# A change to a kernel

A Trainium2 kernel in Tile for eight cores. Each change is traced through the code before it is run; then its result is given, and at the end why.

## The inputs

From the reference program:

~~~python
D_MODEL = 1024
BATCH = 1
SEQ = 2048
DEPTH = 1
PLE_DIM = 256
RW_HEADS = 8
RW_HEAD = 64
RW_DIM = RW_HEADS * RW_HEAD
RW_DECAY_LORA = 64
RW_A_LORA = 64
RW_GATE_LORA = 128
RW_GN_EPS = 64e-5
HG_HEADS = 4
HG_EXPAND = 128
HG_HEAD_V = 128
HG_KDIM = HG_HEADS * HG_EXPAND
HG_VDIM = HG_HEADS * HG_HEAD_V
HG_CHUNK = 64
N_BRANCH = 2
C_R = 0
C_K = C_R + RW_DIM
C_V = C_K + RW_DIM
C_WD = C_V + RW_DIM
C_AD = C_WD + RW_DECAY_LORA
C_GD = C_AD + RW_A_LORA
C_RW_END = C_GD + RW_GATE_LORA
C_Q = C_RW_END
C_F = C_Q + HG_KDIM
C_I = C_F + HG_KDIM
C_OG = C_I + HG_VDIM
C_GATE = C_OG + HG_VDIM
N_IN = C_GATE + N_BRANCH * D_MODEL
RW_COLS = C_RW_END
N_GROUPS = 4
EXPERTS_PER_GROUP = 8
N_EXPERTS = N_GROUPS * EXPERTS_PER_GROUP
TOP_K = 2
D_EXPERT = 512
MOE_BLOCK = 128
LN_EPS = 1e-5
RMS_EPS = 1e-6
DEEPNORM_ALPHA = (2 * DEPTH) ** 0.25
DEEPNORM_BETA = (8 * DEPTH) ** -0.25
kernel_name = 'hybrid_rwkv7_hgrn2_hmoe_deepnorm'
_first_inputs = setup_float32
~~~

The reference program's inputs, by name, type and shape, before any split over the cores:

~~~text
x: bfloat16 [1, 2048, 1024]
p: bfloat16 [1, 1, 2048, 256]
w_in: bfloat16 [1, 1024, 5888]
rw_mu: bfloat16 [1, 1792]
rw_w0: bfloat16 [1, 512]
rw_w_up: bfloat16 [1, 64, 512]
rw_a0: bfloat16 [1, 512]
rw_a_up: bfloat16 [1, 64, 512]
rw_g_up: bfloat16 [1, 128, 512]
rw_k_k: bfloat16 [1, 512]
rw_k_a: bfloat16 [1, 512]
rw_r_k: bfloat16 [1, 8, 64]
rw_gn_w: bfloat16 [1, 512]
rw_gn_b: bfloat16 [1, 512]
w_a_out: bfloat16 [1, 512, 1024]
hg_lb_logits: bfloat16 [2, 512]
hg_norm_w: bfloat16 [1, 512]
w_b_out: bfloat16 [1, 512, 1024]
w_o: bfloat16 [1, 1024, 1024]
ln1_g: bfloat16 [1, 1024]
ln1_b: bfloat16 [1, 1024]
router_g_w: bfloat16 [1, 1024, 4]
router_g_b: bfloat16 [1, 4]
router_e_w: bfloat16 [1, 1024, 32]
router_e_b: bfloat16 [1, 32]
w1: bfloat16 [1, 32, 1024, 512]
w3: bfloat16 [1, 32, 1024, 512]
w2: bfloat16 [1, 32, 512, 1024]
ln2_g: bfloat16 [1, 1024]
ln2_b: bfloat16 [1, 1024]
w_pe: bfloat16 [1, 256, 1024]
w_pg: bfloat16 [1, 1024, 1024]
~~~

## The kernel

This version passes the check below. Parts that the changes do not touch are left out, as marked.

~~~python
# ... lines 1 to 6 stand in the diff
U32 = mybir.dt.uint32
I32 = mybir.dt.int32
AF = mybir.ActivationFunctionType
OP = mybir.AluOpType
AX = mybir.AxisListType
LIFE = {
    "xo2": (6, 6), "bo": (3, 3),
    "cmat": (3, 5),
    "hlf": (1, 4), "hd0": (2, 3), "hd32": (2, 3), "hd64": (2, 3), "hd3": (2, 4), "hexp": (2, 3), "rmh": (2, 4), "KD": (2, 4), "QD": (2, 4), "KI": (2, 4),  "L1": (2, 4), "L2": (2, 4),
    "prT": (0, 9), "omT": (0, 9), "hpT": (0, 9), "hmask": (0, 9), "pmask": (0, 9), "pidf": (0, 9), "rmask": (0, 5),
    "xT0": (0, 1), "xT1": (0, 1), "lor": (0, 1), "wr": (0, 1), "wh": (0, 1), "wup": (0, 1), "gup": (0, 1),
    "rkA": (1, 1), "rkB": (1, 1), "hsg": (1, 2), "r_r": (1, 3), "r_k": (1, 2), "sw": (1, 2), "aa": (1, 2),
    "k2": (1, 3),
    "E1": (1, 4), "AR": (1, 4), "Bt": (1, 3), "Kt": (1, 3),
    "Vu": (1, 4), "Bu": (2, 4), "Ku": (2, 4), "Au": (2, 4),
    "NM": (3, 4), "KM": (3, 4), "M1": (3, 4), "X32": (3, 4), "YL": (4, 5),
    "ln2_g": (8, 9), "ln2_b": (8, 9), "wpg": (8, 9), "wpe": (8, 9), "x1f": (6, 9), "meta": (6, 9), "mr": (6, 7),
    "wlist": (7, 8), "gidx": (7, 8), "sidx": (7, 8),
    "wa": (4, 6),
    "wb": (4, 6),
    "wo": (4, 6),
    "ln1_g": (4, 6),
    "ln1_b": (4, 6),
# ... lines 30 to 32 left out
    "xoT": (0, 3),
    "zb": (0, 5),
    "io8": (0, 7),
    "pb4": (0, 7),
    "ltri": (0, 7),
    "rm16": (0, 7),
    "io128": (0, 7),
    "tokid": (0, 7),
    "iop": (0, 7),
    "iot": (0, 7),
    "lneps": (0, 9),
    "geps": (0, 5),
    "hepsb": (0, 5),
    "nmask": (0, 5),
    "r_v": (1, 3),
    "gg": (1, 3),
    "rk": (1, 3),
    "rkw": (1, 3),
    "x1h": (6, 9),
# ... lines 52 to 57 stand in the diff
    "w1_0": (6, 8),
    "w1_1": (6, 8),
    "w3_0": (6, 8),
    "w3_1": (6, 8),
    "w2_0": (6, 8),
    "w2_1": (6, 8),
    "w1_2": (7, 8),
    "w3_2": (7, 8),
    "w2_2": (7, 8),
    "w1_3": (7, 8),
    "w3_3": (7, 8),
    "w2_3": (7, 8),
}
G8 = [list(range(8))]
A8 = ("core_a", "core_b", "hbm")
ALPHA = 2.0 ** 0.25
C0 = float(np.exp(-0.5))
CAP = 192
C_R, C_K, C_V, C_WD, C_GD, C_Q, C_F, C_I, C_OG, C_GATE = (
# ... lines 77 to 96 left out
def kernel(tc, ins, outs):
    nc = tc.nc
    pid = nc.partition_id()
    out = outs[0]
    V, A, PE, GP = nc.vector, nc.scalar, nc.tensor, nc.gpsimd
    def dbg(name, ap, dtype=None):
        if DEBUG:
            t = nc.dram_tensor("dbg_" + name, list(ap.shape), ap.dtype)
            nc.sync.dma_start(t[tuple(slice(None) for _ in ap.shape)], ap)
# ... lines 106 to 124 left out
    head64 = pid * 64
    hd = pid % 4
    sh_ = pid // 4
# ... lines 128 to 130 left out
    def collect(outap, inap, **kw):
        with tc.collective(replica_groups=G8, shared_outs=[outap], sems=1) as cc:
            (r,) = cc.sems
            inc = cc.remote_dma_broadcast_einops(outap, inap, remote_sem=r, **kw)
            cc.wait_inc(r, inc, acquire=[outap])
    from contextlib import ExitStack
    with ExitStack() as root:
        pp = root.enter_context(tc.sbuf_pool(name="persist", bufs=1))
        psp = root.enter_context(tc.psum_pool(name="ps", bufs=1))
        placed, cache = [], {}
        LIM = 188 * 1024
        def T(name, shape, dt, a, b, bufs=1, tag=None):
            key = "%s_%d_%d" % (tag or name, a, b)
            sz = {F32: 4, U32: 4, I32: 4}.get(dt, 2)
            for d in shape[1:]:
                sz *= d
            sz = (sz + 31) // 32 * 32
            if key not in cache:
                need, off = sz * bufs, 0
                busy = sorted((o, o + z) for (o, z, p, q) in placed if not (q < a or p > b))
                for (o, e) in busy:
                    if off + need <= o:
                        break
                    off = max(off, e)
                if off + need > LIM:
                    print("MEMFAIL", name, off, need, a, b, [sum(z for (o, z, p, q) in placed if p <= f <= q) for f in range(10)])
                    for nm, (o, z) in sorted(cache.items(), key=lambda t: t[1]):
                        print("   ", nm, o, z)
                assert off + need <= LIM
                placed.append((off, need, a, b))
                cache[key] = (off, sz)
            off, sz0 = cache[key]
            assert sz <= sz0, (name, sz, sz0)
            return pp.tile(shape, dt, name=name, tag=key, bufs=bufs, offset=off)
        def ps(dtype=F32, n=512, tag="ps", bufs=6):
            return psp.tile([128, n], dtype, tag=tag, bufs=bufs, name=tag)
        ident = T("ident", [128, 128], BF, 0, 9)
        ones = T("ones", [128, 128], BF, 0, 9)
        V.memset(ones[:], 1.0)
        GP.affine_select(out=ident[:], in_=ones[:], pattern=[[-1, 128]], compare_op=OP.is_equal,
                         fill=0.0, base=0, channel_multiplier=1)
        ident16 = T("ident16", [128, 128], F16, 0, 9)
        V.tensor_copy(ident16[:], ident[:])
        bones = T("bones", [128, 128], BF, 0, 9)
# ... lines 175 to 177 left out
        mones = T("mones", [128, 64], BF, 0, 9)
        V.memset(mones[:], -1.0)
        msku = T("msku", [128, 2, 64], BF, 0, 9)
        mskm = T("mskm", [128, 64], BF, 0, 9)
        for h in range(2):
            s = slice(h * 64, h * 64 + 64)
            GP.affine_select(out=msku[s, 0, :], in_=mones[s, :], pattern=[[1, 64]], compare_op=OP.is_gt,
                             fill=0.0, base=0, channel_multiplier=-1)
            GP.affine_select(out=msku[s, 1, :], in_=ones[s, 0:64], pattern=[[1, 64]], compare_op=OP.is_ge,
                             fill=0.0, base=0, channel_multiplier=-1)
            GP.affine_select(out=mskm[s, :], in_=mones[s, :], pattern=[[-1, 64]], compare_op=OP.is_gt,
                             fill=0.0, base=0, channel_multiplier=1)
        mskh = T("mskh", [128, 128], BF, 0, 9)
        GP.affine_select(out=mskh[:], in_=ones[:], pattern=[[1, 128]], compare_op=OP.is_ge,
                         fill=0.0, base=0, channel_multiplier=-1)
        xo = T("xo", [128, 2, 1024], BF, 0, 0)
        nc.sync.dma_start(xo[:], x_d[bass.ds(pid * 256, 256), :].rearrange("(n p) d -> p n d", p=128))
        po = T("po", [128, 2, 256], BF, 8, 9)
        gates = T("gates", [128, 2, 2048], F16, 2, 6)
        merged = T("merged", [128, 2, 1024], BF, 6, 6)
        ya_r = T("ya_r", [128, 8, 128], BF, 5, 6)
        yb_r = T("yb_r", [128, 8, 256], BF, 4, 6)
        ph = [0, 0]
        class Mem:
            def tile(self, shape, dt, name=None, tag=None, bufs=1):
                a, b = LIFE.get(tag or name, tuple(ph))
                return T(name, shape, dt, a, b, bufs, tag)
        mem = Mem()
# ... lines 206 to 211 left out
        prow = (pid * 256 + 2047) % 2048
        nc.sync.dma_start(xp[:], x_d[bass.ds(prow, 1), :])
# ... lines 214 to 216 left out
        def prow64(names, ap, q=nc.scalar):
# ... lines 218 to 220 left out
            for i, m in enumerate(names):
                R_[m] = nr + i
            nr += n
        def prow128(names, ap, q=nc.scalar):
# ... lines 225 to 227 left out
            for i, m in enumerate(names):
# ... lines 229 to 231 left out
        mu3 = ins["rw_mu"][0:1, 0:1536].rearrange("o (i c) -> o i c", c=512)[:, :, bass.ds(head64, 64)]
# ... lines 233 to 248 left out
        for i, off in ((0, C_R), (1, C_K), (3, C_V)):
            nc.sync.dma_start(wr[:, :, i, :], win[:, bass.ds(head64 + off, 64)].rearrange("(k p) f -> p k f", p=128))
# ... lines 251 to 255 left out
        GP.iota(iov[:], pattern=[[1, 8]], base=0, channel_multiplier=0)
        V.tensor_copy(pidf[:], iov[:, bass.ds(pid, 1)])
        V.tensor_scalar(pmask[:], pidf[:], 1.0, None, OP.min)
        pz = ps(BF, 1024)
        for k in range(8):
            PE.transpose(pz[:, k * 2:k * 2 + 1], xp[0:1, k * 128:(k + 1) * 128], ident[0:1, 0:1])
        V.tensor_scalar(xoT[:, 0, :, 0], pz[:, 0:16].rearrange("p (k two) -> p k two", two=2)[:, :, 0], pmask[:], None, OP.mult)
        xT = []
        for n in range(2):
            pt = ps(BF, 1024)
            for k in range(8):
                PE.transpose(pt[:, k * 128:(k + 1) * 128], xo[:, n, k * 128:(k + 1) * 128], ident[:])
# ... lines 268 to 271 left out
            xT.append(pa.tile([128, 8, 8, 129], BF, name="xT%d" % n))
        with tc.collective(replica_groups=G8, shared_outs=[xT[0][:], xT[1][:]], sems=2) as cc:
            incs = [cc.remote_dma_broadcast_einops(xT[n][:], xoT[:, n], remote_sem=cc.sems[n], repeat="R p k t -> S p R k t")
                    for n in range(2)]
            for n in range(2):
                cc.wait_inc(cc.sems[n], incs[n], acquire=[xT[n][:]])
        wh = pa.tile([128, 8, 4, 128], BF, name="wh")
        for i, off in ((1, C_F), (0, C_Q), (2, C_I), (3, C_OG)):
            whl = nc.sync.dma_start(wh[:, :, i, :], win[:, bass.ds(hd * 128 + off, 128)].rearrange("(k p) f -> p k f", p=128))
# ... lines 281 to 288 left out
        for i in range(2):
            pl = ps()
            for k in range(8):
                PE.matmul(pl[:, 0:258], lhsT=wl[:, k, i * 128:(i + 1) * 128], rhs=xoT[:, :, k, :], start=(k == 0), stop=(k == 7))
            pls.append(pl)
        pT = ps(BF, 1024)
        PE.transpose(pT[:, 0:nr], prm[0:nr].rearrange("p a b -> p (a b)"), ident[0:nr, 0:nr])
# ... lines 296 to 307 left out
        for i in range(2):
# ... lines 309 to 311 left out
            V.tensor_scalar(t1[:], pl3[:, :, 0:128], P_("mul%d" % i), None, OP.mult)
            t2 = wk.tile([128, 2, 128], F32, name="lt2", bufs=2)
            V.scalar_tensor_tensor(t2[:], pl3[:, :, 1:129], O_("mul%d" % i), t1[:], OP.mult, OP.add)
# ... lines 315 to 317 left out
            else:
                A.activation(t2[:], t2[:], AF.Tanh, scale=0.5)
                lastlo = V.tensor_scalar(lo[:, 1], t2[:], 0.5, 0.5, OP.mult, OP.add)
        lor = pa.tile([128, 8, 2, 256], BF, name="lor")
        collect(lor[:], lo[:].rearrange("p i h t -> p i (h t)"), repeat="R p i t -> S p R i t")
        io8 = mem.tile([128, 8], F32, name="io8")
        GP.iota(io8[:], pattern=[[1, 8]], base=0, channel_multiplier=0, allow_small_or_imprecise_dtypes=True)
        pidx = mem.tile([128, 8], F32, name="pidx")
        GP.iota(pidx[:], pattern=[[4, 8]], base=0, channel_multiplier=0, allow_small_or_imprecise_dtypes=True)
        pb4 = mem.tile([128, 1], F32, name="pb4")
        V.tensor_copy(pb4[:], pidx[:, bass.ds(pid, 1)])
        ltri = mem.tile([128, 128], BF, name="ltri")
        GP.affine_select(out=ltri[:], in_=ones[:], pattern=[[1, 128]], compare_op=OP.is_gt, fill=0.0, base=0, channel_multiplier=-1)
        rm16 = mem.tile([128, 4, 16], F32, name="rm16")
        V.memset(rm16[:], 1.0)
        V.memset(rm16[:, :, 0:1], 0.0)
        io128 = mem.tile([128, 128], F16, name="io128")
        GP.iota(io128[:], pattern=[[1, 128]], base=0, channel_multiplier=0, allow_small_or_imprecise_dtypes=True)
        tokid = mem.tile([128, 16], F16, name="tokid")
        GP.iota(tokid[:].rearrange("p (r n) -> p r n", n=2), pattern=[[128, 8], [1024, 2]], base=1, channel_multiplier=1, allow_small_or_imprecise_dtypes=True)
        iop = mem.tile([128, 1], F32, name="iop")
        GP.iota(iop[:], pattern=[[0, 1]], base=2049, channel_multiplier=1, allow_small_or_imprecise_dtypes=True)
        iot = mem.tile([128, 2, 2], F32, name="iot")
        GP.iota(iot[:], pattern=[[1024, 2], [128, 2]], base=0, channel_multiplier=1, allow_small_or_imprecise_dtypes=True)
        lneps = mem.tile([128, 2], F32, name="lneps")
        V.memset(lneps[:, 0:1], 4e-5)
        V.memset(lneps[:, 1:2], 1e-5)
        geps = mem.tile([128, 1], F32, name="geps")
        V.memset(geps[:], 64e-5)
        hepsb = mem.tile([128, 1], F32, name="hepsb")
        V.memset(hepsb[:], 1e-6)
        nmask = mem.tile([128, 1], F32, name="nmask")
        V.tensor_scalar(hmask[:], pidf[:], 4.0, None, OP.is_ge)
        V.tensor_scalar(nmask[:], hmask[:], -1.0, 1.0, OP.mult, OP.add)
        zb = mem.tile([128, 1024], BF, name="zb")
        V.memset(zb[:], 0.0)
        ph[:] = [1, 1]
        ms = tc.manual_schedule(engines={mybir.EngineType.PE, mybir.EngineType.DVE, mybir.EngineType.Activation, mybir.EngineType.Pool})
        ms.__enter__()
        def arr(name, dt=BF, tag=None, bufs=1):
            return mem.tile([128, 1024], dt, name=name, tag=tag or name, bufs=bufs)
        CG = ((0, 3), (3, 6), (6, 8))
        r_, k_, v_ = arr("r_r"), arr("r_k"), arr("r_v")
        rkh = [arr("rkA"), arr("rkB")]
        def mix(dst, pq, c0, c1, mu, om):
            n = (c1 - c0) * 129
            pq3 = pq[:, 0:n].rearrange("p (c t) -> p c t", t=129)
            tm = wk.tile([128, 3, 128], F32, name="rtm", bufs=3)
            A.activation(tm[:, 0:c1 - c0, :], pq3[:, :, 0:128], AF.Copy, scale=mu)
            V.scalar_tensor_tensor(dst[:, c0 * 128:c1 * 128].rearrange("p (c t) -> p c t", t=128),
                                   pq3[:, :, 1:129], om, tm[:, 0:c1 - c0, :], OP.mult, OP.add)
        def proj_rk(h):
            for (c0, c1) in CG:
                pq = ps()
# ... lines 372 to 374 left out
            HH = slice(h * 64, h * 64 + 64)
            HO = slice(64 - h * 64, 128 - h * 64)
            nc.sync.dma_start(k_[HH, :], rkh[h][HO, :])
            V.tensor_copy(r_[HH, :], rkh[h][HH, :])
        def proj_v():
            for (c0, c1) in CG:
                pq = ps()
# ... lines 382 to 388 left out
        def lora_up(g, nm):
            cs = slice(g * 512, g * 512 + 512)
            pq = ps()
            for h in range(2):
                hs = slice(h * 64, h * 64 + 64)
                ts = slice(h * 128, h * 128 + 128)
# ... lines 395 to 400 left out
            if nm == "w":
                A.activation(sw[:, cs], pq[:], AF.Tanh, bias=HP_("rw_w0"), scale=0.5)
                V.tensor_scalar(sw[:, cs], sw[:, cs], 0.5, 0.5, OP.mult, OP.add)
            elif nm == "a":
                at_ = mem.tile([128, 512], F32, name="at_", bufs=2)
                A.activation(at_[:], pq[:], AF.Tanh, bias=HP_("rw_a0"), scale=0.5)
# ... lines 407 to 417 left out
        A.activation(ld[:], ld[:], AF.Tanh, scale=0.5)
# ... lines 419 to 429 left out
        def hproj(g, i):
            pq = ps()
            for k in range(8):
                PE.matmul(pq[:], lhsT=wh[:, k, i, :], rhs=xT[g][:, bass.ds(sh_ * 4, 4), k, 1:129], start=(k == 0), stop=(k == 7))
            if i == 1:
                sg = wk.tile([128, 512], F32, name="hsg", bufs=2)
                A.activation(sg[:], pq[:], AF.Tanh, scale=0.5)
                V.tensor_scalar(half(hk, g), r4(sg[:]), noml[:], homl[:], OP.mult, OP.add)
                hsg_[g] = sg
            elif i == 0:
                sq = wk.tile([128, 512], F32, name="hsq", tag="w512", bufs=4)
                A.activation(sq[:], pq[:], AF.Tanh, scale=0.5)
                V.scalar_tensor_tensor(half(hq, g), r4(sq[:]), 1.0, r4(pq[:]), OP.add, OP.mult)
            else:
                A.activation(half(hog, g), r4(pq[:]), AF.Tanh, scale=0.5)
        def hprojv(g):
            pv = ps()
            for n in range(4):
                m = g * 4 + n
                for k in range(8):
                    PE.matmul(pv[:, n * 128:(n + 1) * 128], lhsT=xT[m % 2][:, bass.ds(sh_ * 4 + m // 2, 1), k, 1:129],
                              rhs=wh[:, k, 2, :], start=(k == 0), stop=(k == 7))
            A.copy(hv[:, g * 4:g * 4 + 4, :], pv[:].rearrange("p (n v) -> p n v", n=4))
        def gate(cch):
            wg = wk.tile([128, 8, 256], BF, name="wg", bufs=3)
            after(nc.sync.dma_start(wg[:], win[:, C_GATE + cch * 256:C_GATE + (cch + 1) * 256].rearrange("(k p) f -> p k f", p=128)), lastlo)
            for n in range(2):
                pg = ps()
                for k in range(8):
                    PE.matmul(pg[:, 0:256], lhsT=xoT[:, n, k, 1:129], rhs=wg[:, k, :], start=(k == 0), stop=(k == 7))
                A.activation(gates[:, n, cch * 256:(cch + 1) * 256], pg[:, 0:256], AF.Tanh, scale=0.5)
        def tokmajor(name, src, neg=False, eng="v"):
            o = phR.tile([128, 8, 2, 64], BF, name=name)
            pt = ps(BF, 1024)
            for c in range(8):
                PE.transpose(pt[:, c * 128:(c + 1) * 128], src(c), ident[:])
            if neg:
                A.activation(o[:].rearrange("p c h j -> p (c h j)"), pt[:], AF.Copy, scale=-1.0)
# ... lines 468 to 486 left out
        GP.memset(E1[:, :, 0:1], 1.0)
        Ei = arr("Ei", F32)
        sq = arr("sq", tag="t1")
        A.activation(sq[:], k_[:], AF.Square, scale=P_("rw_k_k"))
        rn = arr("rn", F32)
        lnb = phR.tile([128, 1], F32, name="lnb")
        GP.memset(lnb[:], 10.0 * float(np.log(2.0)))
        for g in range(2):
            cs = slice(g * 512, g * 512 + 512)
            pq = ps()
            PE.matmul(pq[:], lhsT=bones[:], rhs=sq[:, cs], start=True, stop=True)
            V.tensor_scalar(rn[:, cs], pq[:], 1e-24, None, OP.max)
        A.preload_act_table_set("natural_log_exp_and_others")
        A.activation(rn[:], rn[:], AF.Ln, scale=float(2.0 ** 20))
        A.activation(half(hlf, 0), r4(hsg_[0][:]), AF.Ln, scale=homl[:], bias=hlb[:])
        A.activation(rn[:], rn[:], AF.Exp, scale=-0.5, bias=lnb[:])
        A.activation(E1[:, :, 1:65], cum3, AF.Exp, scale=-C0)
        A.activation(Ei[:], cum[:], AF.Exp, scale=C0)
        for i in (1, 0, 3):
            hproj(1, i)
        A.preload_act_table_set("natural_log_exp_and_others")
        A.activation(half(hlf, 1), r4(hsg_[1][:]), AF.Ln, scale=homl[:], bias=hlb[:])
# ... lines 509 to 529 left out
        GP.tensor_mul(q3(Bh), q3(Bt), PC)
        GP.tensor_mul(q3(Kh), q3(Kt), PC)
# ... lines 532 to 539 left out
        def hgrn_pre():
# ... lines 541 to 543 left out
            GP.memset(rmh[:], 1.0)
            GP.memset(rmh[:, :, 0:1], 0.0)
# ... lines 546 to 550 left out
            GP.tensor_sub(df[:].rearrange("p (c t) -> p c t", t=32), hb32, hb32[:, :, 15:16].to_broadcast([128, 32, 32]))
            dl = []
            for t in (32, 64):
# ... lines 554 to 556 left out
                for hf in range(2):
                    GP.tensor_sub(d[:, :, hf, :], h4[:, :, hf, :], h4[:, :, 0, t - 1:t].to_broadcast([128, n, t]))
                dl.append(d)
            d3 = wk.tile([128, 8, 128], F32, name="hd3")
            GP.tensor_sub(d3[:], hb3, hb3[:, :, 127:128].to_broadcast([128, 8, 128]))
            HG.update(hb=hb, hb3=hb3, df=df, dl=dl, d3=d3)
            ph[:] = ph0
        def hgrn_elem():
# ... lines 565 to 571 left out
            def expmul(name, src, diff, scale):
                o = ht(name)
                e = ht("hexp", dt=F32)[:] if name == "QD" else diff
                A.activation(e, diff, AF.Exp, scale=scale)
                GP.tensor_mul(o[:], e, src)
# ... lines 577 to 583 left out
            for nm, t, d in (("L1", 32, dl[0]), ("L2", 64, dl[1])):
                n = 512 // t
                e4 = d
                A.activation(e4[:, :, 0, :], d[:, :, 0, :], AF.Exp, scale=-1.0)
                A.activation(e4[:, :, 1, :], d[:, :, 1, :], AF.Exp)
                o = ht(nm, (n, 2, t))
                for hf, src in ((0, hk), (1, hq)):
                    GP.tensor_mul(o[:, :, hf, :], e4[:, :, hf, :], src[:].rearrange("p (c two t) -> p c two t", two=2, t=t)[:, :, hf, :])
# ... lines 592 to 595 left out
            A.activation(hD[:], hb3[:, :, 127], AF.Exp)
# ... lines 597 to 602 left out
        HS = [slice(0, 64), slice(64, 128)]
        idh = lambda x: ident[HS[x], HS[x]]
        def fam(width, emit, store, src="h"):
# ... lines 606 to 608 left out
            for g in range(ng):
                banks = []
                for a in range(2):
                    b_ = ps()
                    banks.append(b_)
                for ci in range(per):
                    c = g * per + ci
                    for o_ in range(2):
                        for a in range(2):
                            emit(banks[a][HS[o_], ci * width:(ci + 1) * width], c, a, o_)
# ... lines 619 to 636 left out
        def s_mask(dst, mk):
            def f(src, c0, c1, h):
                V.tensor_tensor(dst[:, c0:c1, h, :], src, bc(mk, c1 - c0, 1), OP.mult)
# ... lines 640 to 643 left out
        def s_cp(dst, lo_=0, hi_=None):
            def f(src, c0, c1, a):
                evac(dst[:, c0:c1, a, :], src)
            return f
        def hgrn_rest():
# ... lines 649 to 652 left out
            for g in range(2):
                pat = ps()
# ... lines 655 to 659 left out
                for n in range(4):
                    c = g * 4 + n
                    for b in range(4):
                        s = slice(c * 128 + b * 32, c * 128 + b * 32 + 32)
# ... lines 664 to 680 left out
            pk = ps(BF, 1024)
            for c in range(8):
                PE.transpose(pk[:, c * 128:(c + 1) * 128], KI[:, c * 128:(c + 1) * 128], ident[:])
# ... lines 684 to 694 left out
            for g in range(2):
                ph_ = ps()
# ... lines 697 to 713 left out
            collect(s_r[:], s_end[:], repeat="R p v -> S p R v")
# ... lines 715 to 720 left out
            V.tensor_scalar(Sall[:, 0, :], s_r[:, bass.ds(hd, 1), :].rearrange("p a v -> p (a v)"), hmask[:], None, OP.mult)
# ... lines 722 to 728 left out
            GP.tensor_copy(Sb[:], Sall[:, 0:8, :])
# ... lines 730 to 735 left out
            for g in range(2):
                po_ = ps()
# ... lines 738 to 745 left out
                pos_.append(po_)
            for g in range(2):
                o2 = wk.tile([128, 512], BF, name="ho2", bufs=2)
                A.activation(o2[:], pos_[g][:], AF.Square)
                pss = ps()
                PE.matmul(pss[:], lhsT=ones[:], rhs=o2[:], start=True, stop=True)
                pss_.append(pss)
# ... lines 753 to 756 left out
            A.preload_act_table_set("natural_log_exp_and_others")
            rrs = [wk.tile([128, 512], F32, name="hrr", bufs=2) for g in range(2)]
            for g in range(2):
                A.activation(rrs[g][:], pss_[g][:], AF.Ln, scale=1.0 / 512, bias=hepsb[:])
            for g in range(2):
                A.activation(rrs[g][:], rrs[g][:], AF.Exp, scale=-0.5)
# ... lines 763 to 767 left out
            for g in range(2):
# ... lines 769 to 782 left out
                GP.tensor_scalar(yb[:, 1, g * 2:g * 2 + 2, :], yf3, hmask[:], None, OP.mult)
            dbg("yb", yb[:])
            collect(yb_r[:], yb[:].rearrange("p s a t -> p (s a) t"), rearrange="R p S f -> S p R f")
# ... lines 786 to 789 left out
        def rk_late():
            GP.tensor_mul(rk[:], r_[:], k2[:])
            GP.tensor_scalar(rkw[:], bones[:], P_("rw_r_k"), None, OP.mult)
            V.scalar_tensor_tensor(cmat[:], bones[:], -1.0 / 64, ident[:], OP.mult, OP.add)
        def bonus():
            for g in range(2):
                cs = slice(g * 512, g * 512 + 512)
                pb = ps()
# ... lines 798 to 865 left out
        gb = {}
        def load_gb(nms):
            for nm in nms:
                gb[nm] = mem.tile([128, 1024], BF, name=nm)
                nc.sync.dma_start(gb[nm][:], ins[nm][0:1, :].partition_broadcast(128))
        load_gb(("ln1_g", "ln1_b"))
# ... lines 872 to 901 left out
        def s_q(src, c0, c1, u):
            V.tensor_tensor(QT[:, c0:c1, u, :], src, ART5[:, c0:c1, u, 1, :], OP.add)
# ... lines 904 to 906 left out
        V.tensor_copy(dgi[0:64, :], ident[0:64, 0:64])
        V.tensor_copy(dgi[64:128, :], ident[64:128, 64:128])
        DG = phR.tile([128, 8, 2, 64], BF, name="DG")
        V.tensor_tensor(DG[:].rearrange("p c u j -> p (c u) j"), bc(dgi[:], 16, 1), PC, OP.mult)
        def s_g(src, c0, c1, u):
            V.tensor_tensor(GG[:, c0:c1, u, :], src, DG[:, c0:c1, u, :], OP.add)
# ... lines 913 to 917 left out
        def s_h(src, c0, c1, u):
            evac(HTf[:, c0:c1, u, :], src)
# ... lines 920 to 924 left out
        fam(64, e_y, lambda src, c0, c1, u: evac(YL[:, c0:c1, u, :], src))
# ... lines 926 to 928 left out
        for c in range(8):
            for h in range(2):
                for u in range(2):
# ... lines 932 to 935 left out
                    else:
                        PE.matmul(yps[u][HS[h], c * 64:c * 64 + 64], lhsT=prev[HS[h], :], rhs=QT[HS[h], c, u, :],
                                  start=True, stop=True)
                        sp_ = ps()
# ... lines 940 to 951 left out
        for g in range(2):
            pc_ = ps()
            PE.matmul(pc_[:], lhsT=cmat[:], rhs=yfl[:, g * 512:g * 512 + 512], start=True, stop=True)
            pcs.append(pc_)
        for g in range(2):
            y2 = wk.tile([128, 512], BF, name="y2", bufs=2)
            A.activation(y2[:], pcs[g][:], AF.Square)
            pv2 = ps()
            PE.matmul(pv2[:], lhsT=bones[:], rhs=y2[:], start=True, stop=True)
            pvs.append(pv2)
        for g in range(2):
            rs = wk.tile([128, 512], F32, name="grs", bufs=2)
            A.activation(rs[:], pvs[g][:], AF.Ln, scale=1.0 / 64, bias=geps[:])
            rss.append(rs)
        for g in range(2):
            A.activation(rss[g][:], rss[g][:], AF.Exp, scale=-0.5)
        for g in range(2):
            cs = slice(g * 512, g * 512 + 512)
# ... lines 970 to 975 left out
        collect(ya_r[:], ya[:].rearrange("p (S t) -> p S t", S=8), rearrange="R p S f -> S p R f")
# ... lines 977 to 981 left out
        nc.sync.dma_start(xo2[:], x_d[bass.ds(pid * 256, 256), :].rearrange("(n p) d -> p n d", p=128))
# ... lines 983 to 1001 left out
        ND = [(n, d, slice(d * 512, d * 512 + 512), slice(n * 128, n * 128 + 128)) for n in range(2) for d in range(2)]
        for n, d, ds_, ns_ in ND:
            p2 = ps()
            for r in range(4):
                PE.matmul(p2[:], lhsT=ybs[:, r, ns_], rhs=wb[:, r, ds_], start=(r == 0), stop=(r == 3))
            V.scalar_tensor_tensor(m2[:, n, ds_], gates[:, n, 1024 + d * 512:1536 + d * 512], 1.0, p2[:], OP.add, OP.mult)
        for n, d, ds_, ns_ in ND:
            p1 = ps()
            for r in range(4):
                PE.matmul(p1[:], lhsT=yap[:, r, ns_], rhs=wa[:, r, ds_], start=(r == 0), stop=(r == 3))
            m1 = mem.tile([128, 512], F32, name="m1", bufs=2)
            V.scalar_tensor_tensor(m1[:], gates[:, n, ds_], 1.0, p1[:], OP.add, OP.mult)
            GP.tensor_add(merged[:, n, ds_], m1[:], m2[:, n, ds_])
        mT = mem.tile([128, 8, 256], BF, name="mT")
        for n in range(2):
            pt = ps(BF, 1024)
            for k in range(8):
                PE.transpose(pt[:, k * 128:(k + 1) * 128], merged[:, n, k * 128:(k + 1) * 128], ident[:])
            p3 = pt[:].rearrange("p (k t) -> p k t", k=8)
            V.tensor_copy(mT[:, 0:4, n * 128:(n + 1) * 128], p3[:, 0:4])
# ... lines 1022 to 1052 stand in the diff
            for k in range(8):
                PE.transpose(pt[:, k * 128:(k + 1) * 128], x1h[:, n, k * 128:(k + 1) * 128], ident16[:])
            evac(x1T[:], pt[:].rearrange("p (k t) -> p k t", k=8), "a")
            pr = ps()
            for k in range(8):
                PE.matmul(pr[:, 0:36], lhsT=x1T[:, k, :], rhs=wrt[:, k, :], start=(k == 0), stop=(k == 7))
            lg = mem.tile([128, 40], F32, name="lg", bufs=2)
            V.memset(lg[:, 4:8], -1e30)
            V.tensor_add(lg[:, 0:4], pr[:, 0:4], rb[:, 0:4])
            V.tensor_add(lg[:, 8:40], pr[:, 4:36], rb[:, 4:36])
            mx = mem.tile([128, 8], F32, name="mx", bufs=2)
            ix = mem.tile([128, 8], U32, name="ix", bufs=2)
            V.max(mx[:], lg[:, 0:8])
            V.max_index(ix[:], mx[:], lg[:, 0:8])
            gi = mem.tile([128, 1], F32, name="gi", bufs=2)
            V.tensor_copy(gi[:], ix[:, 0:1])
            nmx = mem.tile([128, 1], F32, name="nmx", bufs=2)
            V.tensor_scalar(nmx[:], mx[:, 0:1], -1.0, None, OP.mult)
            eg = mem.tile([128, 4], F32, name="eg", bufs=2)
            sgm = mem.tile([128, 1], F32, name="sgm", bufs=2)
            A.activation(eg[:], lg[:, 0:4], AF.Exp, bias=nmx[:], accum_out=sgm[:])
# ... lines 1074 to 1080 left out
            ix2 = mem.tile([128, 8], U32, name="ix2", bufs=2)
# ... lines 1082 to 1088 left out
            A.activation(dl[:], dl[:], AF.Exp)
# ... lines 1090 to 1093 left out
        dbg("x1f", x1h[:])
        dbg("meta", meta[:])
        mr = mem.tile([128, 8, 2, 4], F32, name="mr")
        with tc.collective(replica_groups=G8, shared_outs=[x1_dram[0:1024, :]], sems=1) as cc:
            i0 = cc.remote_dma_broadcast_einops(x1_dram[0:1024, :], x1b[:, 0, :], remote_sem=cc.sems[0], repeat="R p d -> S (R p) d")
            x1w0 = (cc, i0)
            cc.wait_inc(cc.sems[0], i0, acquire=[x1_dram[0:1024, :]])
        with tc.collective(replica_groups=G8, shared_outs=[mr[:], x1_dram[1024:2048, :]], sems=2) as cc:
            i1 = cc.remote_dma_broadcast_einops(x1_dram[1024:2048, :], x1b[:, 1, :], remote_sem=cc.sems[1], repeat="R p d -> S (R p) d")
            i0 = cc.remote_dma_broadcast_einops(mr[:], meta[:], remote_sem=cc.sems[0], repeat="R p n m -> S p R n m")
            cc.wait_inc(cc.sems[0], i0, acquire=[mr[:]])
            cc.wait_inc(cc.sems[1], i1, acquire=[x1_dram[1024:2048, :]])
# ... lines 1106 to 1112 left out
        lle = V.tensor_scalar(le[:], T16[:, :, 0:2], pb4[:], None, OP.subtract)
# ... lines 1114 to 1119 left out
        pc = ps()
# ... lines 1121 to 1130 left out
        cnt = mem.tile([128, 2], I32, name="cnt")
        V.tensor_scalar(cnt[:, 0:1], cmx[:], 127.0, None, OP.add)
        V.tensor_single_scalar(cnt[:, 0:1], cnt[:, 0:1], 7, OP.arith_shift_right)
        V.tensor_copy(cnt[:, 1:2], cmx[:])
# ... lines 1135 to 1137 left out
        plist = ps()
        posT = pos[:].rearrange("p j t -> p t j")
        for k in range(2):
# ... lines 1141 to 1151 left out
            pm_ = mem.tile([128, 16], F16, name="pm%d" % k)
# ... lines 1153 to 1156 left out
            ch = mem.tile([128, 16], F16, name="ch%d" % k)
            V.tensor_scalar(ch[:], col[:], -1.0, None, OP.add)
            wk16 = mem.tile([128, 16], F16, name="wk%d" % k)
            V.tensor_copy(wk16[:], T16[:, :, 2 + k])
            ohp = mem.tile([128, 16, 128], F16, name="ohp%d" % k)
            V.tensor_tensor(ohp[:], bc(io128[:], 16, 1), pm_[:].unsqueeze(2).to_broadcast([128, 16, 128]), OP.is_equal)
            ohb = mem.tile([128, 16, 64], F16, name="ohb%d" % k)
            V.tensor_tensor(ohb[:], bc(io128[:, 0:64], 16, 1), ch[:].unsqueeze(2).to_broadcast([128, 16, 64]), OP.is_equal)
            rh = mem.tile([128, 16, 2, 64], F16, name="rh%d" % k)
            V.tensor_tensor(rh[:, :, 0, :], ohb[:], tokid[:].unsqueeze(2).to_broadcast([128, 16, 64]), OP.mult)
            GP.tensor_tensor(rh[:, :, 1, :], ohb[:], wk16[:].unsqueeze(2).to_broadcast([128, 16, 64]), OP.mult)
# ... lines 1168 to 1172 left out
        wlist = mem.tile([128, 64], F32, name="wlist")
        A.copy(wlist[:], plist[:, 64:128])
        gidx = mem.tile([128, 64], U32, name="gidx")
        V.tensor_scalar(gidx[:], tl[:], -1.0, 0.0, OP.add, OP.max)
        emp = mem.tile([128, 64], F32, name="emp")
        V.tensor_scalar(emp[:], tl[:], 0.0, iop[:], OP.is_equal, OP.mult)
        sidx = mem.tile([128, 64], U32, name="sidx")
        V.scalar_tensor_tensor(sidx[:], tl[:], -1.0, emp[:], OP.add, OP.add)
        rix = mem.tile([128, 2, 2], U32, name="rix")
        for n in range(2):
            gii = mem.tile([128, 1], I32, name="gii", bufs=2)
            V.tensor_copy(gii[:], meta[:, n, 0:1])
            V.tensor_single_scalar(gii[:], gii[:], 3, OP.arith_shift_right)
            gsrc = mem.tile([128, 1], F32, name="gsrc", bufs=2)
            V.tensor_copy(gsrc[:], gii[:])
            for q in range(2):
                V.scalar_tensor_tensor(rix[:, n, q:q + 1], gsrc[:], 256.0, iot[:, n, q:q + 1], OP.mult, OP.add)
        ph[:] = [8, 8]
        wpg = mem.tile([128, 8, 1024], BF, name="wpg")
        wpe = mem.tile([128, 2, 1024], BF, name="wpe")
        def load_late(dep):
            after(nc.sync.dma_start(wpe[:], ins["w_pe"][0].rearrange("(r p) d -> p r d", p=128)), dep)
            after(nc.sync.dma_start(po[:], ins["p"][0, 0, bass.ds(pid * 256, 256), :].rearrange("(n p) d -> p n d", p=128)), dep)
            for nm in ("ln2_g", "ln2_b"):
                gb[nm] = mem.tile([128, 1024], BF, name=nm)
# ... lines 1198 to 1203 stand in the diff
                                  in_offset=bass.IndirectOffsetOnAxis(ap=ix, axis=0))
            return xg
        def xpose(xg, m, xTe, t0):
            pt = ps(BF, 1024)
            for k in range(8):
                PE.transpose(pt[:, k * 128:k * 128 + m], xg[0:m, k * 128:(k + 1) * 128], ident[0:m, 0:m])
            p3 = pt[:].rearrange("p (k t) -> p k t", k=8)
            c_ = V.tensor_copy(xTe[:, 0:4, t0:t0 + m], p3[:, 0:4, 0:m])
            A.copy(xTe[:, 4:8, t0:t0 + m], p3[:, 4:8, 0:m])
            return c_
        def up(j, xTe, n, hT):
            w1, w3 = w13["w1", j], w13["w3", j]
            for f in range(4):
                p1, p3 = ps(), ps()
                for k in range(8):
                    PE.matmul(p1[:, 0:n], lhsT=w1[:, k, f * 128:(f + 1) * 128], rhs=xTe[:, k, 0:n], start=(k == 0), stop=(k == 7))
                for k in range(8):
                    PE.matmul(p3[:, 0:n], lhsT=w3[:, k, f * 128:(f + 1) * 128], rhs=xTe[:, k, 0:n], start=(k == 0), stop=(k == 7))
                sl = mem.tile([128, CAP], F32, name="sl", bufs=2)
                A.activation(sl[:, 0:n], p1[:, 0:n], AF.Silu)
                V.tensor_mul(hT[:, f, 0:n], sl[:, 0:n], p3[:, 0:n])
        def down(j, hT, t0, m, wcol, ix):
            w2 = w2s[j]
            yr = mem.tile([128, 1024], BF, name="yr", bufs=2)
            for d in range(2):
                p2 = ps()
                for f in range(4):
                    PE.matmul(p2[0:m, :], lhsT=hT[:, f, t0:t0 + m], rhs=w2[:, f, d * 512:(d + 1) * 512], start=(f == 0), stop=(f == 3))
                if d == 0:
                    V.tensor_scalar(yr[0:m, 0:512], p2[0:m, :], wcol, None, OP.mult)
                else:
                    A.activation(yr[0:m, 512:1024], p2[0:m, :], AF.Copy, scale=wcol)
            GP.indirect_dma_start(out=y_dram[:, :], out_offset=bass.IndirectOffsetOnAxis(ap=ix, axis=0),
                                  in_=yr[0:m, :], in_offset=None, compute_op=OP.add, oob_is_err=True)
        cix = mem.tile([128, 4, 2, 2], U32, name="cix")
        for j in range(4):
# ... lines 1240 to 1245 stand in the diff
                xgs[j, b] = gather(j * 16 + b, m, cix[0:m, j, b, 0:1])
        for j in range(4):
            xTe = mem.tile([128, 8, CAP], BF, name="xTe", bufs=2)
            for b, m in ((0, 128), (1, CAP - 128)):
                lxp = xpose(xgs[j, b], m, xTe, b * 128)
            if j == 0:
                load_w2(2, lxp)
                load_w13(3, lxp)
                load_w2(3, lxp)
                load_late(lxp)
            hT = mem.tile([128, 4, CAP], BF, name="hT", bufs=2)
            up(j, xTe, CAP, hT)
# ... lines 1258 to 1263 stand in the diff
                    for k in range(2):
                        PE.transpose(pt[:, k * 128:(k + 1) * 128], po[:, n, k * 128:(k + 1) * 128], ident[:])
                    evac(pT_[:], pt[:, 0:256].rearrange("p (k t) -> p k t", k=2))
                    for d in range(2):
                        pe = ps()
# ... lines 1269 to 1274 stand in the diff
                    for n in range(2)]
# ... lines 1276 to 1297 stand in the diff
            pt = ps(F16, 1024)
            for k in range(8):
                PE.transpose(pt[:, k * 128:(k + 1) * 128], x2[:, k * 128:(k + 1) * 128], ident16[:])
            p3 = pt[:].rearrange("p (k t) -> p k t", k=8)
# ... lines 1302 to 1307 stand in the diff
                for k in range(8):
# ... lines 1309 to 1316 stand in the diff
~~~

## The check

Each version is built for the chip and then run in the instruction-level simulator with its race detector on. The run must end, and the outputs must be finite and agree with the reference within bounds. A version can fail by a data race, a semaphore race, a deadlock, NaN or inf, wrong values, a read of memory that it has not written, or a refusal by the build. The simulator fills memory that was never written with NaN and refuses most reads of bytes that still belong to an earlier tile. Tile gives a tile its slot at its first write; tiles of one tag take their slots in the order in which the code first writes them, while other ready work may be reordered; a deadlock over slots is found when the kernel is built.

## Change 1, to the kernel above

~~~diff
--- before.py
+++ after.py
@@ -1,6 +1,8 @@
 import numpy as np
 import concourse.bass as bass
 from concourse import mybir
+from concourse.libnrt import PhysicalAddress
+from concourse.replica_groups import get_dma_mask_from_physical, logical_to_physical_core_id
 F32 = mybir.dt.float32
 BF = mybir.dt.bfloat16
 F16 = mybir.dt.float16
@@ -52,6 +54,7 @@
     "x1b": (6, 8),
     "rix": (7, 9),
     "pe_": (8, 9),
+    "x1a": (8, 9),
     "gw": (3, 5),
     "gbo": (3, 5),
     "cnt": (7, 8),
@@ -1022,31 +1025,38 @@
             A.copy(mT[:, 4:8, n * 128:(n + 1) * 128], p3[:, 4:8])
         x1h = mem.tile([128, 2, 1024], F16, name="x1h")
         x1b = mem.tile([128, 2, 1024], BF, name="x1b")
-        def layernorm(dst, src, g, b, eps):
+        def layernorm(dst, srcs, g, b, eps, pool=False):
             st = mem.tile([128, 2, 6], F32, name="lnst", bufs=2)
             for i in range(2):
-                V.bn_stats(st[:, i, :], src[:, i * 512:(i + 1) * 512])
+                V.bn_stats(st[:, i, :], srcs[i])
             mv = mem.tile([128, 2], F32, name="lnmv", bufs=2)
             V.bn_aggr(mv[:], st[:])
-            rs = mem.tile([128, 2], F32, name="lnrs", bufs=2)
-            A.activation(rs[:, 0:1], mv[:, 1:2], AF.Ln, bias=eps)
-            A.activation(rs[:, 0:1], rs[:, 0:1], AF.Exp, scale=-0.5)
-            V.scalar_tensor_tensor(rs[:, 1:2], mv[:, 0:1], -1.0, rs[:, 0:1], OP.mult, OP.mult)
+            rs = mem.tile([128, 1], F32, name="lnrs", bufs=2)
+            if pool:
+                GP.tensor_scalar(rs[:], mv[:, 1:2], eps, -0.5, OP.add, OP.pow)
+            else:
+                A.activation(rs[:], mv[:, 1:2], AF.Ln, bias=eps)
+                A.activation(rs[:], rs[:], AF.Exp, scale=-0.5)
             xn = mem.tile([128, 1024], F16, name="xn", bufs=2)
-            A.activation(xn[:], src, AF.Identity, scale=rs[:, 0:1], bias=rs[:, 1:2])
+            for i in range(2):
+                V.tensor_scalar(xn[:, i * 512:(i + 1) * 512], srcs[i], mv[:, 0:1], rs[:], OP.subtract, OP.mult)
             V.tensor_mul(xn[:], xn[:], g)
             V.tensor_add(dst, xn[:], b)
         A.preload_act_table_set("natural_log_exp_and_others")
         meta = mem.tile([128, 2, 4], F32, name="meta")
+        ress = []
         for n in range(2):
-            res = mem.tile([128, 1024], F32, name="res", bufs=2)
+            res = mem.tile([128, 1024], F16, name="res", bufs=2)
             for d in range(2):
                 ds_ = slice(d * 512, d * 512 + 512)
                 p1 = ps()
                 for k in range(8):
                     PE.matmul(p1[:], lhsT=mT[:, k, n * 128:(n + 1) * 128], rhs=wo[:, k, ds_], start=(k == 0), stop=(k == 7))
                 V.scalar_tensor_tensor(res[:, ds_], xo2[:, n, ds_], 2.0 * ALPHA, p1[:], OP.mult, OP.add)
-            layernorm(x1h[:, n, :], res[:], gb["ln1_g"][:], gb["ln1_b"][:], lneps[:, 0:1])
+            ress.append(res)
+        for n in range(2):
+            res = ress[n]
+            layernorm(x1h[:, n, :], [res[:, 0:512], res[:, 512:1024]], gb["ln1_g"][:], gb["ln1_b"][:], lneps[:, 0:1])
             GP.tensor_copy(x1b[:, n, :], x1h[:, n, :])
             x1T = mem.tile([128, 8, 128], F16, name="x1T", bufs=2)
             pt = ps(F16, 1024)
@@ -1198,6 +1208,7 @@
                 after(nc.sync.dma_start(gb[nm][:], ins[nm][0:1, :].partition_broadcast(128)), dep)
             after(nc.sync.dma_start(wpg[:], ins["w_pg"][0].rearrange("(r p) d -> p r d", p=128)), dep)
         pe_ = mem.tile([128, 2, 1024], F16, name="pe_")
+        x1a = mem.tile([128, 2, 1024], F16, name="x1a")
         def gather(c0, m, ix):
             xg = mem.tile([128, 1024], BF, name="xg", bufs=8)
             GP.indirect_dma_start(out=xg[0:m, :], out_offset=None, in_=x1_dram[:, :],
@@ -1240,6 +1251,25 @@
             for b in range(2):
                 V.tensor_copy(cix[:, j, b, 0:1], gidx[:, j * 16 + b:j * 16 + b + 1])
                 V.tensor_copy(cix[:, j, b, 1:2], sidx[:, j * 16 + b:j * 16 + b + 1])
+        def overflow():
+            cmax = nc.values_load(cnt[0:1, 1:2], min_val=0, max_val=2048, skip_runtime_bounds_check_because="count of 2048 tokens")
+            nblk = nc.values_load(cnt[0:1, 0:1], min_val=0, max_val=16, skip_runtime_bounds_check_because="blocks of 2048 tokens")
+            with tc.If(cmax > CAP):
+                for j in range(4):
+                    V.tensor_scalar(sidx[0:CAP - 128, j * 16 + 1:j * 16 + 2], iop[0:CAP - 128], -1.0, None, OP.add)
+                with tc.For_i(1, nblk, 1) as b:
+                    for j in range(4):
+                        ci = mem.tile([128, 2], U32, name="ci", bufs=2)
+                        wc = mem.tile([128, 1], F32, name="wc", bufs=2)
+                        V.tensor_copy(ci[:, 0:1], gidx[:, bass.ds(b + j * 16, 1)])
+                        V.tensor_copy(ci[:, 1:2], sidx[:, bass.ds(b + j * 16, 1)])
+                        V.tensor_copy(wc[:], wlist[:, bass.ds(b + j * 16, 1)])
+                        xg = gather(0, 128, ci[:, 0:1])
+                        xTe = mem.tile([128, 8, CAP], BF, name="xTe", bufs=2)
+                        xpose(xg, 128, xTe, 0)
+                        hT = mem.tile([128, 4, CAP], BF, name="hT", bufs=2)
+                        up(j, xTe, 128, hT)
+                        down(j, hT, 0, 128, wc[:], ci[:, 1:2])
         xgs = {}
         for j in range(4):
             for b, m in ((0, 128), (1, CAP - 128)):
@@ -1258,6 +1288,7 @@
             for b, m in ((0, 128), (1, CAP - 128)):
                 down(j, hT, b * 128, m, wlist[0:m, j * 16 + b:j * 16 + b + 1], cix[0:m, j, b, 1:2])
             if j == 2:
+                A.mul(x1a[:], x1h[:], ALPHA)
                 for n in range(2):
                     pT_ = mem.tile([128, 2, 128], BF, name="pT_", bufs=2)
                     pt = ps(BF, 1024)
@@ -1269,6 +1300,7 @@
                         for k in range(2):
                             PE.matmul(pe[:], lhsT=pT_[:, k, :], rhs=wpe[:, k, d * 512:(d + 1) * 512], start=(k == 0), stop=(k == 1))
                         A.mul(pe_[:, n, d * 512:(d + 1) * 512], pe[:], 0.5)
+        overflow()
         with tc.collective(replica_groups=G8, shared_outs=[yr_dram[0:1024, :], yr_dram[1024:2048, :]], sems=2) as cc:
             hn = [slice(n * 1024, n * 1024 + 1024) for n in range(2)]
             incs = [cc.remote_dma_broadcast_einops(yr_dram[hn[n], :], y_dram[hn[n], :], remote_sem=cc.sems[n], rearrange="R (S t) d -> S (R t) d")
@@ -1276,22 +1308,24 @@
             for n in range(2):
                 cc.wait_inc(cc.sems[n], incs[n], acquire=[yr_dram[hn[n], :]])
         ph[:] = [9, 9]
-        A.preload_act_table_set("natural_log_exp_and_others")
-        x2s = []
+        x2s, yss = [], []
         for n in range(2):
-            yg = []
+            ys = [ps(), ps()]
+            for d in range(2):
+                PE.matmul(ys[d][:], lhsT=ident16[:], rhs=x1a[:, n, d * 512:(d + 1) * 512], start=True, stop=False)
+            yss.append(ys)
+        for n in range(2):
             for q in range(2):
                 t = mem.tile([128, 1024], BF, name="yg", bufs=4)
                 GP.indirect_dma_start(out=t[:], out_offset=None, in_=yr_dram[:, :],
                                       in_offset=bass.IndirectOffsetOnAxis(ap=rix[:, n, q:q + 1], axis=0))
-                yg.append(t)
-            mo = mem.tile([128, 1024], F16, name="mo", bufs=2)
-            V.tensor_add(mo[:], yg[0][:], yg[1][:])
-            res = mem.tile([128, 1024], F32, name="res", bufs=2)
-            V.scalar_tensor_tensor(res[:], x1h[:, n, :], ALPHA, mo[:], OP.mult, OP.add)
+                for d in range(2):
+                    PE.matmul(yss[n][d][:], lhsT=ident[:], rhs=t[:, d * 512:(d + 1) * 512], start=False, stop=(q == 1))
+        for n in range(2):
             x2 = mem.tile([128, 1024], F16, name="x2", bufs=2)
-            layernorm(x2[:], res[:], gb["ln2_g"][:], gb["ln2_b"][:], lneps[:, 1:2])
+            layernorm(x2[:], [yss[n][0][:], yss[n][1][:]], gb["ln2_g"][:], gb["ln2_b"][:], 1e-5, True)
             x2s.append(x2)
+        obs = []
         for n in range(2):
             x2 = x2s[n]
             x2T = mem.tile([128, 8, 128], F16, name="x2T", bufs=2)
@@ -1302,6 +1336,8 @@
             V.tensor_copy(x2T[:, 0:4], p3[:, 0:4])
             A.copy(x2T[:, 4:8], p3[:, 4:8])
             ob = mem.tile([128, 1024], BF, name="ob", bufs=2)
+            xpe = mem.tile([128, 1024], F16, name="xpe", bufs=2)
+            GP.tensor_add(xpe[:], x2[:], pe_[:, n, :])
             for d in range(2):
                 ds_ = slice(d * 512, d * 512 + 512)
                 pg = ps()
@@ -1309,8 +1345,22 @@
                     PE.matmul(pg[:], lhsT=x2T[:, k, :], rhs=wpg[:, k, ds_], start=(k == 0), stop=(k == 7))
                 sg = mem.tile([128, 512], F16, name="sg", bufs=2)
                 A.activation(sg[:], pg[:], AF.Tanh, scale=0.5)
-                V.scalar_tensor_tensor(sg[:], sg[:], 1.0, pe_[:, n, ds_], OP.add, OP.mult)
-                V.tensor_add(ob[:, ds_], sg[:], x2[:, ds_])
-            fin = mem.tile([128, 8, 1024], BF, name="fin", bufs=2)
-            collect(fin[:], ob[:], repeat="R p d -> S p R d")
-            nc.sync.dma_start(out[0].rearrange("(r n p) d -> p r n d", r=8, n=2)[:, :, n, :], fin[:])
+                V.tensor_mul(sg[:], sg[:], pe_[:, n, ds_])
+                V.tensor_add(ob[:, ds_], sg[:], xpe[:, ds_])
+            obs.append(ob)
+        fin = mem.tile([128, 2, 8, 1024], BF, name="fin")
+        oview = out[0].rearrange("(r n p) d -> p r n d", r=8, n=2)
+        with tc.collective(replica_groups=G8, shared_outs=[fin[:]], sems=4) as cc:
+            for arm in tc.SwitchCoreId([mybir.EngineType.Pool, mybir.EngineType.SP]):
+                rank = arm.logical % 8
+                phys = [logical_to_physical_core_id(arm.logical - rank + r, arm.node_id_4) for r in range(8)]
+                dst = PhysicalAddress.from_phys(phys[0], node_id=arm.node_id_4)
+                masks = [get_dma_mask_from_physical(p, phys[0]) for p in phys]
+                pieces = [(n, d, slice(d * 512, d * 512 + 512)) for n in range(2) for d in range(2)]
+                for i, (n, d, ds_) in enumerate(pieces):
+                    cc.remote_dma(fin[:, n, rank, ds_], obs[n][:, ds_], remote_sem=cc.sems[i], pid=dst.pnc, routing_id=dst.rid,
+                                  dma_engine_mask=masks[rank])
+                if rank == 0:
+                    for i, (n, d, ds_) in enumerate(pieces):
+                        cc.wait_inc(cc.sems[i], sum(bin(m).count("1") for m in masks), acquire=[fin[:, n, :, ds_]])
+                        nc.sync.dma_start(oview[:, :, n, ds_], fin[:, n, :, ds_])
~~~

### Trace

1. The diff, in order.
 - Imports: `PhysicalAddress`, `get_dma_mask_from_physical`, `logical_to_physical_core_id`.
 - `LIFE`: `x1a` gets phases (8, 9).
 - `layernorm`: takes two source halves; `rs` shrinks to one column; a Pool `pow` path appears; `xn` moves from ScalarE to VectorE.
 - Phase 6: `res` becomes F16, and both `res` tiles are made before either layernorm.
 - `x1a` tile; `overflow()` is defined and called after the expert loop; `A.mul(x1a...)` sits at j == 2.
 - Phase 9: residual and expert sum move to PSUM (`yss`, four banks of tag `ps`); `mo`, `res` and a table preload go.
 - Tail: `xpe`, the gate formula, one `fin` tile, and `remote_dma` to rank 0 with four semaphores in place of the broadcast.

2. Layernorm arithmetic. Before, `xn = src*rs0 + (-mean*rs0)`; now it is `(src - mean) * rs`, the same value. `bn_stats` reads 512 columns per half, so `st[:, 0, :]` and `st[:, 1, :]` are both written before `bn_aggr`. The two pointer scalars `mv[:, 0:1]` and `rs[:]` are both F32, so they have the same dtype, which the Trainium skill's VectorE page requires of two [P, 1] scalars in one instruction. Phase 6 passes the `lneps[:, 0:1]` pointer to the ScalarE path; phase 9 passes the float 1e-5 to `GP.tensor_scalar(... OP.add, OP.pow)`, with power -0.5. Its operands are SBUF tiles, so no Pool access reaches PSUM.

3. Phase 6 slots. `res` has bufs=2 and exactly two tiles exist, kept in `ress`. Four `p1` banks are taken in turn, each released by its `scalar_tensor_tensor`. Then n=0 takes `pt` and `pr`. With six buffers nothing is held across. F16 `res` costs a rounding of about 2^-11 relative; `x1h` was F16 already. That could move a router decision only at a near tie. No bound is broken on the printed lines.

4. `x1a`. Does a writer precede the reader? `A.mul(x1a[:], x1h[:], ALPHA)` runs once at j == 2 and covers both n. `x1h` lives (6, 9). The readers are the phase 9 matmuls. Size is 2*1024*2 = 4096 bytes. Phase 9 loses `mo` (4 KiB) and F32 `res` (8 KiB) and gains `xpe` (4 KiB) and `x1a` (4 KiB); `fin` stays 32 KiB. Phase 8 grows by 4 KiB plus small `ci` and `wc`; a total cannot be formed exactly from the printed lines.

5. PSUM accumulation. Trip n=0: `ys` takes two banks and the matmul with `ident16` uses `start=True, stop=False`. Trip n=1 takes two more, four of six. Then gather (n, q) feeds `lhsT=ident[:], rhs=t[...]`, `start=False`, with stop at q=1. Could one group clear another's bits? Each tile is [128, 512] F32, exactly 2 KiB and one bank, so each `start` clears only its own bank. Each group mixes an F16 product and two BF16 products, all accumulated in FP32. The sum is alpha*x1 + yg0 + yg1, equal to the old `res`.

6. Bank pressure afterwards. `pt` for n=0 is the fifth bank and the first `pg` the sixth; the next waits for `yss[0][0]`, whose readers are `bn_stats` and `tensor_scalar`, both earlier in code. The four gathers are ahead of the Pool `pow` in code and depend only on `yr_dram` and `rix` (7, 9). `yg` has four slots for four tiles. No cycle appears.

7. `overflow()` control. `cnt[0:1, 1:2]` holds the maximum count and `cnt[0:1, 0:1]` is (max+127)>>7; both are written in phase 7 and live through 8. With max ≤ 192 the branch is skipped. Inside, b from 1 to at most 15 gives column j*16+b ≤ 63, inside 64 columns. `xg`, `xTe`, `hT`, `sl`, `yr` keep their phase 8 keys, as `ph` is still [8, 8]. The main path's indices are already in `cix`, so rewriting `sidx[0:64]` cannot alter them.

8. One read in that branch outlives its table: `iop[0:CAP - 128]` is read in phase 8, while `LIFE` gives `"iop": (0, 7)`. Could a phase 8 tile own those bytes? `T` places first-fit among overlapping phases, so tiles starting at 8 may take them. Such a tile's first write would wait for the last reader of `iop`, which comes later in the code: a slot cycle if that reader depends on the tile or on work behind it. `tokid`, `iop`, `iot` and `lneps` are each 32 bytes and requested in a row, so first-fit tends to put them side by side, and `lneps` lives to 9. That would leave `iop` in the last 64 bytes of a gap, filled from its bottom, where large phase 8 tiles rarely reach. Offsets depend on left-out allocations; the overlap is possible and not shown.

9. Gate formula. Before: (tanh + 1)*pe + x2. Now `tensor_mul(sg, sg, pe_)` plus `xpe` = x2 + pe. Equal. `GP.tensor_add` reads `x2` and `pe_`, both SBUF and already written. The removed preload only chose a table; the Trainium skill's ScalarE page says a load is put before each activation that needs one.

10. Final transfer. Each rank sends four pieces to `fin[:, n, rank, ds_]` at the physical core of rank 0; the destinations are disjoint by rank and piece. `shared_outs=[fin[:]]` puts the receivers' readiness in the collective. Does each wait count fully? Piece i has its own semaphore; rank 0 waits for the sum of popcounts over all eight masks, while sender r uses `masks[r]`. If every masked engine posts one, the full sum is met only when all eight senders landed. Different pieces cannot fill each other's count. Then `oview[:, :, n, ds_]`, shape [128, 8, 512], matches `fin[:, n, :, ds_]`; the row order r, n, p equals the old one.

11. Other ranks no longer write `out`. The switch is built explicitly around rank 0, so the gathered result belongs to that core; whether other copies are compared is not printed. They never read `fin`, so no unwritten read occurs there. `obs` has two slots for two tiles, never reused while the sends are in flight.

12. Weighing. The riskiest new access is the `iop` read past its stated phase, which could surface as a build-time slot deadlock if a phase 8 tile lies over it; adjacency to `lneps` argues against that. The new remote receive is closed by `cc.wait_inc(cc.sems[i], sum(...), acquire=[fin[:, n, :, ds_]])`. No certain fault stands, so a pass is forecast with the deadlock as the main reserve.

Verdict before the run: it passes the check (chance of passing: 62 in 100).

### Result

The version was refused by the build.

~~~text
AssertionError: tensor_scalar on nc.gpsimd: op0=add and op1=pow must each be one of bypass, add, subtract, mult, max, min, is_equal, is_gt, is_ge, is_le, is_lt, the Pool engine's TENSOR_SCALAR op set (neuron-cc: NCC_IXCG966 "Instruction engine check failed (Pool)"; a bit-vector op pair is a Vector-engine-only form there, NCC_IBIR766). not_equal and the bit-vector ops run on nc.vector.tensor_scalar; divide, pow, mod and abs_max on neither engine's tensor_scalar
~~~

## Trying a fix

The message refuses a `tensor_scalar` on `nc.gpsimd` with op0=add and op1=pow, since the Pool engine's TENSOR_SCALAR op set has no pow. The only such call is `GP.tensor_scalar(rs[:], mv[:, 1:2], eps, -0.5, OP.add, OP.pow)`, which the change added to `layernorm` and which phase 9 reaches by passing `1e-5, True`. The build stops at that call, before any data matters. The message also excludes pow from the VectorE `tensor_scalar`, so moving the line there is no cure. A repair has to supply (variance + 1e-5) to the power -0.5 from permitted operations. The ScalarE branch already does so by Ln and Exp, and `lneps[:, 1:2]` holds 1e-5 through phase 9. The branch needs no Pool form, so the `pool` switch goes, and the table preload that the change removed with the old path returns. No other printed line uses `OP.pow`.

~~~diff
--- before.py
+++ after.py
@@ -1026,5 +1026,5 @@
         x1h = mem.tile([128, 2, 1024], F16, name="x1h")
         x1b = mem.tile([128, 2, 1024], BF, name="x1b")
-        def layernorm(dst, srcs, g, b, eps, pool=False):
+        def layernorm(dst, srcs, g, b, eps):
             st = mem.tile([128, 2, 6], F32, name="lnst", bufs=2)
             for i in range(2):
@@ -1033,9 +1033,6 @@
             V.bn_aggr(mv[:], st[:])
             rs = mem.tile([128, 1], F32, name="lnrs", bufs=2)
-            if pool:
-                GP.tensor_scalar(rs[:], mv[:, 1:2], eps, -0.5, OP.add, OP.pow)
-            else:
-                A.activation(rs[:], mv[:, 1:2], AF.Ln, bias=eps)
-                A.activation(rs[:], rs[:], AF.Exp, scale=-0.5)
+            A.activation(rs[:], mv[:, 1:2], AF.Ln, bias=eps)
+            A.activation(rs[:], rs[:], AF.Exp, scale=-0.5)
             xn = mem.tile([128, 1024], F16, name="xn", bufs=2)
             for i in range(2):
@@ -1309,4 +1306,5 @@
                 cc.wait_inc(cc.sems[n], incs[n], acquire=[yr_dram[hn[n], :]])
         ph[:] = [9, 9]
+        A.preload_act_table_set("natural_log_exp_and_others")
         x2s, yss = [], []
         for n in range(2):
@@ -1324,5 +1322,5 @@
         for n in range(2):
             x2 = mem.tile([128, 1024], F16, name="x2", bufs=2)
-            layernorm(x2[:], [yss[n][0][:], yss[n][1][:]], gb["ln2_g"][:], gb["ln2_b"][:], 1e-5, True)
+            layernorm(x2[:], [yss[n][0][:], yss[n][1][:]], gb["ln2_g"][:], gb["ln2_b"][:], lneps[:, 1:2])
             x2s.append(x2)
         obs = []
~~~

The patched phase 9 call uses the Ln and Exp pair that phase 6 uses, with an epsilon column written once and kept to phase 9. No tile, slot or byte is added, and the PSUM readers stay on VectorE. The refusal came while the code was being traced, so later faults may have been hidden: the phase 8 read of `iop` past its `LIFE` entry (0, 7), the dynamic overflow loop, and the sends to rank 0. These untested parts are the main reserve. Chance of passing: 66 in 100.

The patched version passed the check.

The run confirms that the refusal is gone and that the rest of change 1, apart from the removal of the preload, passes the check; whether it took the branch inside `overflow()` is not printed; the patched version was not run on a chip. The patch cures the fault for the check. It gives up the Pool form of the phase 9 inverse square root, which returns to ScalarE. The restored preload was not tested alone, so its need is not proven.

## Why change 1 failed

The rule comes from the message: op0 and op1 of a `tensor_scalar` on `nc.gpsimd` must each be in the Pool set that it lists, or the build stops, whatever the operands hold. `pow` is not in that set, and it is not allowed on VectorE's `tensor_scalar` either. Before the change, `layernorm` formed the inverse square root in both phases with two ScalarE activations, Ln and then Exp, so no such form was issued. In the changed version phase 6 still took that path, through the default `pool=False`.

On a chip. The build refuses this version, so no program exists and nothing reaches a chip.

The trace in hindsight. Step 2 went wrong. It quoted `GP.tensor_scalar(... OP.add, OP.pow)`, checked the arithmetic, the scalar dtypes and that no operand lies in PSUM, and closed there. Whether Pool's `tensor_scalar` accepts pow was never asked. In the printed kernel, every visible Pool arithmetic op is an add, subtract or multiply, and each visible inverse square root is made by Ln then Exp. A first visible use of `OP.pow`, on Pool, was the place to ask.

Step 2's rule for two [P, 1] scalars was rightly applied to `mv[:, 0:1]` and `rs[:]` on the VectorE `xn` line. In the Pool form `eps` and -0.5 are immediates, so the rule could not clear that instruction. Step 12 carried the gap on: it called the `iop` read the riskiest access and said that no certain fault stood, while the Pool form was one.

Step 8 left open whether a phase 8 tile lies over `iop`. The patched version leaves `LIFE` and `overflow()` alone and passed, so the entry `"iop": (0, 7)` caused no failure in this layout. The offsets are still not shown. Step 10's count by popcount was likewise unchanged in the patched version.

To carry over. When a change moves arithmetic to Pool `tensor_scalar`, check both ops against that instruction's allowed set as well as operands and memory; pow is outside it, per this message.
